# A change to a kernel

A Trainium2 kernel in raw Bass. Each change is traced through the code before it is run; then its result is given, and at the end why.

## The inputs

From the reference program:

~~~python
D_MODEL = 1024
BATCH = 1
SEQ = 512
DEPTH = 1
HEAD_DIM = 64
SCALE = HEAD_DIM ** -0.5
EPS = 1e-6
NEG = -1e30
DIL_PAIRS = ((128, 1), (512, 4), (2048, 16))
N_DIL_GROUPS = len(DIL_PAIRS)
HEADS_A = 8
WIDTH_A = N_DIL_GROUPS * HEADS_A * HEAD_DIM
OUT_A = HEADS_A * HEAD_DIM
ROT_DIM_A = HEAD_DIM // 4
THETA_PARTIAL = 500000.0
HEADS_B_Q = 8
HEADS_B_KV = 2
WIDTH_B_Q = HEADS_B_Q * HEAD_DIM
WIDTH_B_KV = HEADS_B_KV * HEAD_DIM
OUT_B = WIDTH_B_Q
Q_BLOCK = 128
GRID_W = 64
THETA_AXIAL = 10000.0
N_BRANCHES = 2
IN_COLS = 3 * WIDTH_A + WIDTH_B_Q + 2 * WIDTH_B_KV + N_BRANCHES * D_MODEL
N_EXPERTS = 32
TOP_K = 4
D_FF = 1024
SWIGLU_LIMIT = 7.0
SWIGLU_ALPHA = 1.702
EXPERT_BLOCK = 128
DEPTH_2 = 2
CHUNK = 64
NEG_INF = -1e30
N_BRANCH = 3
BR_WIDTH = 512
SGU_BLOCK = 128
SGU_GROUPS = 8
SGU_GROUP_DIM = BR_WIDTH // SGU_GROUPS
MLA_HEADS = 8
MLA_NOPE = 64
MLA_ROPE = 32
MLA_V = 64
MLA_QK = MLA_NOPE + MLA_ROPE
MLA_Q_RANK = 256
MLA_KV_RANK = 128
ROPE_BASE = 10000.0
def setup_inputs(seed=0):
    out = dict(first_inputs(seed))
    for name, value in second_inputs(seed + 1).items():
        if name != "x":
            out[name + "_2"] = value
    return out
def setup_inputs(seed=0):
    import zlib
    import numpy as np
    out = dict(_drawn_inputs(seed))
    spreads = {}
    factors = {'b_gate': 6.055,
     'kn_a': 4.745,
     'qn_b': 3.036,
     'b_gate_up': 3.193,
     'b_down': 3.562,
     'sgu_ln_b_2': 5.314,
     'mla_q_norm_g_2': 5.081,
     'mla_kv_norm_g_2': 3.425}
    for name, (base, spread) in spreads.items():
        noise = np.random.default_rng([zlib.crc32(name.encode()), seed]).standard_normal(out[name].shape)
        drawn = base * np.exp(spread * noise) if base else spread * noise
        out[name] = __import__('jax').numpy.asarray(drawn.astype(out[name].dtype))
    for name, factor in factors.items():
        out[name] = (out[name] * factor).astype(out[name].dtype)
    return out
~~~

## The kernel

This version passes the check below. Parts that the changes do not touch are left out, as marked.

~~~python
from contextlib import ExitStack
import numpy as np
import concourse.bass as bass
from concourse import mybir
P = 128
S = 512
TT = S // P
D = 1024
E = 64
EPS = 1e-6
NEG = -1e30
ATT_SCALE = E ** -0.5
DILATIONS = ((128, 1), (512, 4), (2048, 16))
GRID_W = 64
NE, TOPK = 32, 4
LIMIT, ALPHA = 7.0, 1.702
BS = 96
LPE = -(-S // BS)
WAYS = 1 << 14
PART = -(-WAYS // BS)
# ... lines 21 to 25 left out
I32 = mybir.dt.int32
# ... lines 27 to 29 left out
AX = mybir.AxisListType
# ... lines 31 to 40 left out
HALF = P // 2
# ... lines 42 to 64 left out
        ("ident", np.eye(P)), ("ropeA_c", tiled(ca)), ("ropeA_s", tiled(sa)),
# ... lines 66 to 70 left out
        ("iota_p", np.tile(np.arange(P) * PART, (P, 1))), ("slot1", tiled(np.arange(S * TOPK)) + 1),
# ... lines 72 to 86 left out
def build(nc, A, out):
    ctx = ExitStack()
    with ctx:
        consts = constant_parts()
        AR = ctx.enter_context(nc.sbuf_tensor("arena", [P, 53200], F32))
# ... lines 92 to 97 stand in the diff
        CO = {}
        for n, a in consts:
            CO[n] = off
# ... lines 101 to 107 left out
        SC = off
        PTS = SC + 3072
        QST = PTS + 1536
        SM = QST + 1536
        GROW = SM + 1024
        BIG = GROW + 1536
        LB = BIG + 6144
        POST = MASKA
        def v(o, n, p=P, p0=0):
            return AR[p0:p0 + p, o:o + n]
        def v2(o, a, b, p=P, p0=0):
            return AR[p0:p0 + p, o:o + a * b].rearrange("p (a b) -> p a b", a=a)
        def v3(o, a, b, c, p=P, p0=0):
            return AR[p0:p0 + p, o:o + a * b * c].rearrange("p (a b c) -> p a b c", a=a, b=b)
        def dyn(o, n, p=P, p0=0):
            return AR[p0:p0 + p, bass.ds(o, n)]
        ident = v(CO["ident"], P)
# ... lines 125 to 127 left out
        names = ("ident_in x0_in x1_in x2_in x3_in x_nat x_done post_in gains_in const_in mask_in grow_in norm_sq norm_ms norm_sd norm_h tr tr_free "
# ... lines 129 to 132 left out
                 "slot_in ch0 ch1 ch2 ch3 ch4 ch5 ch_free xt xt_free gu_rdy gu_out act_g sig_g act_rdy rows_out "
                 "y_rdy rsc_rdy tok_rdy scattered all_out bdown_in comb0 comb1 comb2 comb3 gt_rdy x_out "
                 "column_rdy gt_mm row_mm ws_in ws_rdy sgu_mm sgu_seen mla_in raised_mm raised_ev sgu_in ln_sd lat_ms lat_sd lat_rdy "
# ... lines 136 to 149 stand in the diff
        LATER = [n for n in names if n not in FROM_ZERO and n not in FIRST_OF_PE]
        def based(eng, of):
            for n in of:
                eng.sem_inc(SEM[n], BASE)
        def up(count):
            return count + BASE
# ... lines 156 to 158 left out
        V, AC, G, PE = nc.vector, nc.scalar, nc.gpsimd, nc.tensor
# ... lines 160 to 219 left out
        def tr_out(eng, who, c, k, dst, cnt, m=P):
# ... lines 221 to 225 left out
            if who == "act":
                AC.activation(dst, src, ACT.Copy).then_inc(SEM["tr_free"], 1)
            else:
                V.tensor_copy(dst, src).then_inc(SEM["tr_free"], 1)
        def dense_sp(sp, c, k, src, plain=0, quartered=0, done=None):
            D_, F = c.of("D") + plain, c.of("F") + quartered
            M = c.of("M") + (plain if done is None else done)
            for h in range(2):
# ... lines 234 to 242 left out
                sp.dma_start(dst, s_).then_inc(SEM["w0_in" if h == 0 else "w1_in"], 16)
        def dense_pe(pe, c, k, lhsT, kt, ncols, before=None, moving=None, early=None):
            T, L = c.of("T") + k, c.of("L") + k
            for h in range(2):
                pe.wait_ge(SEM["w0_in" if h == 0 else "w1_in"], 16 * L + 16)
# ... lines 248 to 273 left out
        class Quarters:
# ... lines 275 to 279 left out
            def a(self, name):
# ... lines 281 to 283 left out
                th, kh = int(name[1]) - 1, int(name[2]) - 1
# ... lines 285 to 347 left out
            def act(self, act, c, k, f, i, n=512, across=False):
# ... lines 349 to 352 left out
                AC.activation(v(self.parts[i], 2 * w), PS[:, bank, 0:2 * w], ACT.Copy).then_inc(SEM["part_out"], 1)
            def dve(self, dve, c, k, f, i, dst, n=512, across=False):
                F, w = c.of("F") + f, 256 if across else n // 2
                row, col = ((0, 0), (0, 1), (1, 1), (1, 0))[i]
                if across:
                    row, col = col, row
# ... lines 359 to 366 left out
            def gated(self, dve, c, i, gates, merged, begun):
                F = c.of("F")
                row, col = ((0, 0), (0, 1), (1, 1), (1, 0))[i]
# ... lines 370 to 391 left out
        class Norm:
# ... lines 393 to 400 left out
            def lead(self, sp, c):
                sp.dma_start(v(GROW, D), self.gain(c).partition_broadcast(P)).then_inc(SEM["grow_in"], 16)
            def square(self, act, c, tt):
                self.wait_x(act, c, tt)
                AC.activation(self.hb(c)[:, tt], x3[:, tt], ACT.Square, accum_out=self.ss[:, tt:tt + 1]).then_inc(SEM["norm_sq"], 1)
            def root(self, act, c, tt):
                act.wait_ge(SEM["norm_ms"], up(c.of("norm_ms") + tt + 1))
                AC.activation(self.sd[:, tt:tt + 1], self.ss[:, tt:tt + 1], ACT.Sqrt).then_inc(SEM["norm_sd"], 1)
# ... lines 409 to 415 left out
            def scale(self, dve, c, tt, gains=None):
                if tt == 0:
                    dve.wait_ge(SEM["grow_in"], 16 * c.of("grow") + 16)
# ... lines 419 to 441 left out
        def first_norm():
            gains = PS[:, 2:4].rearrange("p a b -> p (a b)")
            def act_(act, c):
                act.wait_ge(SEM["warm"], 1)
# ... lines 446 to 454 left out
            def dve_(dve, c):
                V.memset(v(ONES_ROW, P, 1), 1.0)
                V.memset(v(WARM, 1), 1.0)
                V.drain().then_inc(SEM["warm"], 2)
                dve.wait_ge(SEM["gain_mm"], 1)
# ... lines 460 to 469 left out
            def pe_(pe, c):
                pe.wait_ge(SEM["warm"], 2)
                pe.wait_ge(SEM["grow_in"], 16)
                for h in range(2):
                    last = PE.matmul(PS[:, 2 + h], v(ONES_ROW, P, 1), v(GAIN_ROW + 512 * h, 512, 1), start=True, stop=True)
                last.then_inc(SEM["gain_mm"], 1)
                pe.wait_ge(SEM["ident_in"], 16)
# ... lines 477 to 642 left out
        def constants():
            def sp_(sp, c):
                def tokens(tt):
# ... lines 646 to 660 left out
        def project_first():
            first, inner = qk_tile(0, cfgA, None), qk_tile(0, cfgA, cfgA)
# ... lines 663 to 695 left out
        def attention(a):
# ... lines 697 to 723 left out
            def pe_(pe, c):
# ... lines 725 to 733 left out
                def turn_wide(u):
# ... lines 735 to 737 left out
                    for s in range(2):
                        for q in range(3):
                            for half in range(2):
                                first, n = ((0, P), (P, P), (2 * P, HALF))[q] if half == 0 else ((HALF, P), (HALF + P, P), (0, HALF))[q]
# ... lines 742 to 826 left out
            def act_(act, c):
# ... lines 828 to 833 left out
                def copy(u, some=None):
                    nt = tiles_of[u % TT]
                    act.wait_ge(SEM["pv"], up(c.of("u") + u - 1))
                    for k in some or range(groups_of[u % TT]):
# ... lines 838 to 842 left out
                        AC.activation(v(turn_at(u) + o, n), PS[:, 4 + (c.of("g") + g) % 2, 0:n], ACT.Copy).then_inc(
# ... lines 844 to 950 left out
        def merge_stage(base, WB, GS, nbr, yT, w_branch, w_gate, gate_bias, gb_at, Q, QB_, early=None, by_residue=False):
# ... lines 952 to 975 left out
            def sp_(sp, c0):
                sp_after(sp, c0)
                sp.dma_start(v(gb_at, nbr * D), gate_bias(c0).partition_broadcast(P)).then_inc(SEM["gb_in"], 16)
# ... lines 979 to 1022 left out
            def act_(act, c0):
                for n in range(0, 2):
                    for b in range(nbr):
                        c, cb = at(c0, n, b, 0), at(c0, n, b, 1)
                        def sig(tt):
                            act.wait_ge(SEM["sig_in"], up(c.of("sig") + tt + 1))
                            g = v(GS + 512 * tt if n or b >= over else early(tt), 512)
                            AC.activation(g, g, ACT.Sigmoid).then_inc(SEM["sig_out"], 1)
# ... lines 1031 to 1037 left out
                        gates, branch = Q(c0), branch_of(c0, n, b)
# ... lines 1039 to 1056 left out
            def dve_(dve, c0):
# ... lines 1058 to 1063 left out
                dve.wait_ge(SEM["gb_in"], 16 * c0.of("gb") + 16)
                for n in range(0, 2):
                    for b in range(nbr):
                        c, cb = at(c0, n, b, 0), at(c0, n, b, 1)
                        gates, branch = Q(c0), branch_of(c0, n, b)
# ... lines 1069 to 1113 left out
        def out_stage(mT, turn_last, w_out):
            lead, sp0, pe0 = out_products(mT, turn_last, w_out)
            def sp_(sp, c):
# ... lines 1117 to 1120 left out
                sp.dma_start(v(Y_, D, NE, BS), A["b_down"]).then_inc(SEM["bdown_in"], 16)
                sp.wait_ge(SEM["norm_h"], up(c.of("norm_h") + 4))
                sp.dma_start(H2D.rearrange("(t p) d -> p t d", p=P), norm_ffn.hb(c)).then_inc(SEM["h2_out"], 16)
                sp.wait_ge(SEM["h2_out"], 16)
            def dve_(dve, c0):
                dve.wait_ge(SEM["x_nat"], 16)
# ... lines 1127 to 1141 left out
            def pe_(pe, c):
# ... lines 1143 to 1151 left out
                pe.wait_ge(SEM["slot_in"], 48)
# ... lines 1153 to 1160 left out
        R = SC
        GATES, GT, BT = R + 2560, R + 2624, R + 3200
        WR = R + 3712
        TAB = QST
        FOUND = TAB + 224 + NE * LPE
        KINDS, KEYS, PLACES = FOUND + 9, TAB + 512, TAB + 768
        XG, XT, AT_, GS_, US_, SG_ = HT, HT + 1024, HT + 2048, W + 1024, W + 1536, W + 2048
        Y_, SEL, ONE_E, TOKF, DIAG = (BIG + 24576 + o for o in (0, 1024, 1536, 1664, 1672))
        SUMS = (4, 6, 0, 2)
        LISTS = LPE * NE
        ALLR, ALLT, TOK = W + 2640, W + 2640 + LPE * NE, W + 2600
        BE, BCOL, FEW, LAST = SM + 64, SM + 128, SM + 192, SM + 256
        def weights_in(sp, u, of):
            sp.dma_start(v(BIG + 4096 * u, 4096), of(A["w_experts"], u)).then_inc(SEM[f"ch{u}"], 16)
        def clear_rows(sp):
            sp.wait_ge(SEM["const_in"], 16)
            sp.dma_start(YD.rearrange("(p k) (h n) -> p (k h) n", p=P, h=2),
                         v(CO["zeros"], 512).unsqueeze(1).to_broadcast([P, 32, 512])).then_inc(SEM["cleared"], 16)
# ... lines 1179 to 1182 left out
        def gather(pool, n):
            pool.wait_ge(SEM["tok_rdy"], up(n))
            apart(pool, n)
            G.indirect_dma_start(out=v(XG, D), out_offset=None, in_=H2D,
                                 in_offset=bass.IndirectOffsetOnAxis(ap=v(TOK, 1).bitcast(U32), axis=0),
                                 bounds_check=S - 1, oob_is_err=False).then_inc(SEM["gathered"], 16)
        def router_stage():
            lg, mx, ix, e4, idxf = (v2(R, TT, NE), v2(R + 128, TT, 8), v2(R + 160, TT, 8),
                                    v2(R + 192, TT, 4), v2(R + 208, TT, 4))
            oh = v2(R + 256, 16, NE)
            NOM = R + 1952
            M = v2(NOM + NE, TT, NE)
            tmp = v2(R + 896, 16, NE)
            posd = v2(R + 1408, TT, NE)
            Gm = v2(R + 1536, TT, NE)
# ... lines 1198 to 1204 left out
            gates = v2(GATES, TT, 4)
            def lead(sp, c):
                sp.dma_start(v2(WR, 8, NE), A["w_router"].rearrange("(k p) e -> p k e", p=P)).then_inc(SEM["slot_in"], 16)
                sp.dma_start(brow, A["b_router"].partition_broadcast(P)).then_inc(SEM["slot_in"], 16)
                sp.dma_start(v(BT, 512), A["b_gate_up_T"]).then_inc(SEM["slot_in"], 16)
            def pe_(pe, c):
# ... lines 1211 to 1217 left out
                for a_ in range(16):
                    if a_ % 4 == 0:
                        pe.wait_ge(SEM["addr_rdy"], up(a_ // 4 + 1))
                    last = PE.matmul(PS[:, 0, 0:LISTS], rows_at[:, a_], slots[:, a_].rearrange("p b e -> p (b e)"),
                                     start=(a_ == 0), stop=(a_ == 15))
                last.then_inc(SEM["listed"], 1)
                pe.wait_ge(SEM["gmat_rdy"], up(1))
                for tt in range(TT):
                    PE.transpose(PS[0:NE, 2, tt * P:(tt + 1) * P], Gm[:, tt], ident)
                    last = PE.matmul(PS[BS:P, 3, tt * P:(tt + 1) * P], Gm[:, tt], ident, start=True, stop=True, tile_position=(0, BS))
                last.then_inc(SEM["gt_mm"], 1)
                pe.wait_ge(SEM["kinds_rdy"], up(1))
                PE.matmul(PS[:, 1, 200:202], v(CO["before"], P), v(KINDS, 2), start=True, stop=True)
                PE.matmul(PS[:, 1, 202:204], v(CO["ones"], P), v(KINDS, 2), start=True, stop=True).then_inc(SEM["ranked"], 1)
                pe.wait_ge(SEM["keys_rdy"], up(1))
                PE.matmul(PS[:, 1, 256:384], v(CO["ones"], P), v(KEYS, P), start=True, stop=True).then_inc(SEM["keys_mm"], 1)
                pe.wait_ge(SEM["column_rdy"], up(1))
                for q, col in enumerate((FOUND, FOUND + 4, FOUND + 5)):
                    last = PE.matmul(PS[0:1, 1, 64 * q:64 * q + 64], v(col, 1), v(PLACES, 64), start=True, stop=True)
                last.then_inc(SEM["row_mm"], 1)
            def act_(act, c):
                act.wait_ge(SEM["top_rdy"], up(1))
                AC.activation(e4, e4, ACT.Exp).then_inc(SEM["top_exp"], 1)
                act.wait_ge(SEM["gt_mm"], up(1))
                AC.activation(v(GT, S, NE), PS[0:NE, 2], ACT.Copy)
                AC.activation(v(SEL, S, NE, BS), PS[BS:P, 3], ACT.Copy).then_inc(SEM["gt_rdy"], 1)
# ... lines 1244 to 1249 stand in the diff
                    V.tensor_tensor(lg[:, tt], PS[:, tt, 0:NE], brow, ALU.add)
                    V.drain()
# ... lines 1252 to 1265 left out
                V.tensor_reduce(v(R + 1800, 4), e4, AX.X, ALU.add)
                V.drain()
                V.reciprocal(v(R + 1800, 4), v(R + 1800, 4))
# ... lines 1269 to 1278 stand in the diff
                for tt in range(TT):
                    V.tensor_tensor(tmp[:, 4 * tt:4 * tt + 4], oh[:, 4 * tt:4 * tt + 4],
                                    posd[:, tt].unsqueeze(1).to_broadcast([P, 4, NE]), ALU.mult)
# ... lines 1282 to 1297 left out
                    V.tensor_tensor(rows_at[:, 4 * tt:4 * tt + 4], v(CO["iota_p"], P).unsqueeze(1).to_broadcast([P, 4, P]),
                                    row_f[:, 4 * tt:4 * tt + 4].unsqueeze(2).to_broadcast([P, 4, P]), ALU.is_equal)
                    V.drain().then_inc(SEM["addr_rdy"], 1)
                cnt, nb, cum = v(TAB, NE), v(TAB + 32, NE), v(TAB + 64, NE)
                t1 = v2(TAB + 96, NE, LPE)
                step = v(TAB + 96 + NE * LPE, NE)
                past = v2(TAB + 128 + NE * LPE, 3, NE)
# ... lines 1305 to 1310 stand in the diff
                V.tensor_tensor(t1, cnt.unsqueeze(2).to_broadcast([P, NE, LPE]),
                                v(CO["steps"], LPE).unsqueeze(1).to_broadcast([P, NE, LPE]), ALU.is_gt)
# ... lines 1313 to 1315 left out
                V.tensor_reduce(nb, t1, AX.X, ALU.add)
                V.drain()
                V.tensor_scalar(nb, nb, 1.0, None, ALU.max)
# ... lines 1319 to 1335 stand in the diff
                V.scalar_tensor_tensor(some, row, cum[:, NE - 1:NE], some, ALU.is_lt, ALU.mult)
                V.scalar_tensor_tensor(beyond, row, cum[:, NE - 1:NE], row, ALU.is_ge, ALU.mult)
                V.scalar_tensor_tensor(past[:, 0], cum, row, v(CO["ones"], NE), ALU.is_le, ALU.mult)
# ... lines 1339 to 1357 left out
                V.drain().then_inc(SEM["kinds_rdy"], 1)
                key3, all2, key, whole = v(FOUND + 11, 3), v(FOUND + 14, 2), v(FOUND + 16, 1), v(FOUND + 17, 1).bitcast(I32)
                V.scalar_tensor_tensor(key3[:, 2:3], long, 16.0 / 65536, beyond, ALU.mult, ALU.add)
                dve.wait_ge(SEM["ranked"], up(1))
# ... lines 1362 to 1373 left out
                V.tensor_copy(key, whole)
                V.drain()
                V.tensor_scalar(v(KEYS, P), ident, key, None, ALU.mult)
                V.tensor_scalar(key, key, -8.0, None, ALU.add)
                V.drain().then_inc(SEM["keys_rdy"], 1)
                dve.wait_ge(SEM["keys_mm"], up(1))
                V.tensor_scalar(v(KEYS, P), PS[:, 1, 256:384], key, float(PART), ALU.is_lt, ALU.mult)
                V.drain()
                V.tensor_reduce(key, v(KEYS, P), AX.X, ALU.add)
                V.drain()
# ... lines 1384 to 1391 stand in the diff
                for u in range(0, 1):
                    weights_in(sp, u, lambda w, i: w[0, i])
            def pool_(pool, c):
# ... lines 1395 to 1397 left out
                pool.wait_ge(SEM["h2_out"], 16)
# ... lines 1399 to 1409 left out
        def expert_stage():
# ... lines 1411 to 1414 left out
            def column(at, col):
                return AR[:, bass.ds(col + at, 1)].bitcast(I32)
            J = MAXBLK + 2
            HB, QB = P // 2, P // 4
            def last_block(eng):
                return eng.value_load(v(LAST, 1, 1).bitcast(I32), min_val=NE - 1, max_val=MAXBLK - 1)
# ... lines 1421 to 1429 stand in the diff
                        free = 12 * j + 2 * u + 2
                        sp.wait_ge(SEM["ch_free"], up(free))
# ... lines 1432 to 1434 left out
                for tt in range(TT):
                    sp.wait_ge(SEM["ch_free"], up(12 * final + 2 * tt + 14))
# ... lines 1437 to 1439 left out
                sp.wait_ge(SEM["act_rdy"], up(2 * final + 2))
                apart(sp, 2 * final + 2)
# ... lines 1442 to 1448 stand in the diff
                def gather_T(n, free=0):
                    pe.wait_ge(SEM["gathered"], 16 * n)
                    apart(pe, 16 * n)
                    for q in range(8):
                        last = PE.transpose(PS[:, 4 + q // 4, (q % 4) * P:(q % 4 + 1) * P], xg[:, q * P:(q + 1) * P], ident)
                        if q == 0 and free:
# ... lines 1455 to 1463 stand in the diff
                    apart(pe, j + 1)
                    def arrived(q):
                        pe.wait_ge(SEM[f"ch{q}"], 16 * j + 16)
                        apart(pe, 16 * j + 16)
                    def products(h, ks):
                        for k in ks:
                            for s in range(2):
                                last = PE.matmul(PS[HB * s:HB * (s + 1), 4 + h], xT[:, k, 0:HB], gate_up(2 * h + s, k),
                                                 start=(k == 0), stop=(k == 7))
                        return last
# ... lines 1474 to 1480 left out
                    def turn_products(h, more):
# ... lines 1482 to 1488 left out
                        if more:
                            for f in range(2):
                                for s in range(2):
                                    half = slice(HB * s, HB * (s + 1))
                                    to = PS[:, 2 * h + s].rearrange("p (a f t) -> p f a t", a=2, f=2)
                                    last = PE.transpose(to[:, f, :, HB:BS], v(GV_ + 256 * h + f * P, P, HB, HB * s),
                                                        ident[half, half])
                        last.then_inc(SEM["gu_rdy"], 1)
# ... lines 1497 to 1503 stand in the diff
                            if f % 4 == 0:
                                pe.wait_ge(SEM["act_rdy"], up(2 * j + 1 + f // 4))
# ... lines 1506 to 1517 left out
                    def rows_of_block(more):
                        for h in range(2):
                            for kh in range(2):
                                ks = range(4 * kh, 4 * kh + 4)
                                arrived(2 * h + kh)
                                if h and kh:
                                    turn_products(0, more)
                                last = products(h, ks)
                                if more:
                                    last = more_products(h, ks)
                                last.then_inc(SEM["ch_free"], 2)
                        turn_products(1, more)
                        gather_T(j + 2)
                        down(more)
                    with pe.If(few > 0):
# ... lines 1533 to 1539 stand in the diff
                    for n in range(2):
                        last = PE.matmul(PS[:, SUMS[tt] + n], v(SEL + P * tt, P), v(Y_ + 512 * n, 512), start=start, stop=True)
                    last.then_inc(SEM["comb_mm"], 1)
                def two_rows(tt):
                    pe.wait_ge(SEM["diag_rdy"], up(1))
# ... lines 1545 to 1549 left out
                last_rows(0, True)
                last_rows(1, True)
                for tt in (2, 3):
# ... lines 1553 to 1559 stand in the diff
                    apart(act, n)
                    AC.activation(v(XT, D), PS[:, 4:6].rearrange("p a b -> p (a b)"), ACT.Copy).then_inc(SEM["xt_free"], 1)
                copy_T(1)
                with act.Fori(0, final + 1) as j:
                    few = entry(act, FEW, j, 1)
                    def gate(h):
                        act.wait_ge(SEM["act_g"], up(2 * j + h + 1))
                        apart(act, 2 * j + h + 1)
                        AC.activation(v(SG_, 512), v(GS_, 512), ACT.Sigmoid, scale=ALPHA).then_inc(SEM["sig_g"], 1)
# ... lines 1569 to 1588 left out
                                last = AC.activation(v(Y_ + 256 * g, 256, QB, HB), PS[QB * g:QB * (g + 1), 7 - g // 2, 0:256], ACT.Copy)
                        last.then_inc(SEM["y_rdy"], 1)
                    with act.If(few > 0):
# ... lines 1592 to 1622 stand in the diff
                        dve.wait_ge(SEM["gathered"], 16 * j + 32)
                        apart(dve, 16 * j + 32)
                        V.tensor_copy(tok, column(ALLT, after))
                        V.drain().then_inc(SEM["tok_rdy"], 1)
                    for h in range(2):
                        g, u, s_ = v2(GS_, 4, P), v2(US_, 4, P), v2(SG_, 4, P)
                        def bias(o):
                            return v(BCUR + o + 4 * h, 4).unsqueeze(2).to_broadcast([P, 4, P])
                        dve.wait_ge(SEM["gu_rdy"], up(2 * j + h + 1))
                        apart(dve, 2 * j + h + 1)
                        V.tensor_tensor(g, PS[:, 2 * h].rearrange("p (f t) -> p f t", f=4), bias(0), ALU.add)
                        V.drain()
                        V.tensor_scalar(g, g, LIMIT, None, ALU.min).then_inc(SEM["act_g"], 1)
                        V.tensor_tensor(u, PS[:, 2 * h + 1].rearrange("p (f t) -> p f t", f=4), bias(8), ALU.add)
                        V.drain()
                        V.tensor_scalar(u, u, LIMIT, -LIMIT, ALU.min, ALU.max)
                        V.drain()
                        V.scalar_tensor_tensor(v(US_, 512), v(US_, 512), 1.0, v(GS_, 512), ALU.add, ALU.mult)
                        V.drain()
                        dve.wait_ge(SEM["sig_g"], up(2 * j + h + 1))
                        apart(dve, 2 * j + h + 1)
                        V.tensor_tensor(v(AT_ + 512 * h, 512), v(US_, 512), v(SG_, 512), ALU.mult)
                        V.drain().then_inc(SEM["act_rdy"], 1)
                    if not ends:
                        dve.wait_ge(SEM["rows_out"], up(j))
                        apart(dve, j)
                        V.tensor_copy(rsc, column(ALLR, here)).then_inc(SEM["rsc_rdy"], 1)
                with dve.Fori(0, final) as j:
# ... lines 1651 to 1657 stand in the diff
                def next_rows(n):
                    pool.wait_ge(SEM["xt"], up(n - 1))
                    apart(pool, n - 1)
# ... lines 1661 to 1675 left out
                pool.wait_ge(SEM["cleared"], 16)
# ... lines 1677 to 1683 left out
                pool.wait_ge(SEM["gathered"], final * 16 + 32)
                apart(pool, final * 16 + 32)
            return Stage({}, sp=sp_, pe=pe_, act=act_, dve=dve_, pool=pool_, fenced=False)
        def combine_stage():
            def dve_(dve, c):
                for tt in range(TT):
                    dve.wait_ge(SEM[f"comb{tt}"], 16)
                    weighted_rows(tt, range(4 if tt < 2 else 2))
                    dve.wait_ge(SEM["comb_mm"], up(tt + 1))
# ... lines 1693 to 1740 left out
        def sgu_stage():
# ... lines 1742 to 1744 left out
            def sp_(sp, c):
                sp.wait_ge(SEM["norm_h"], up(c.of("norm_h")))
                l = c.of("layer")
                sp.dma_start(v(POST, D), A["post_g_2"][bass.ds(l, 1)].rearrange("o w -> (o w)").partition_broadcast(P)).then_inc(
# ... lines 1749 to 1751 left out
                sp.dma_start(v2(WS, 8, P), A["sgu_w_T"][bass.ds(l, 1)].rearrange("o s g t -> s (o g) t")).then_inc(SEM["ws_in"], 16)
                sp.dma_start(v(ROW, 1024), A["sgu_ln"][bass.ds(l, 1)].rearrange("o w -> (o w)").partition_broadcast(P)).then_inc(SEM["ws_in"], 16)
                sp.dma_start(v(SM + 32, 8), A["sgu_b_T"][bass.ds(l, 1)].rearrange("o t g -> t (o g)")).then_inc(SEM["ws_in"], 16)
# ... lines 1755 to 1763 left out
            def act_(act, c):
# ... lines 1765 to 1777 left out
                AC.activation(st[:, 4:8], st[:, 4:8], ACT.Sqrt).then_inc(SEM["ln_sd"], 1)
# ... lines 1779 to 1835 left out
        def latent_stages():
# ... lines 1837 to 1841 left out
            def sp_(sp, c):
                sp_after(sp, c)
                sp.dma_start(v2(UQ, 2, 768), uq(c).rearrange("(k p) n -> p k n", p=P)).then_inc(SEM["mla_in"], 16)
                sp.dma_start(v(UKV, 1024), ukv(c)).then_inc(SEM["mla_in"], 16)
                sp.dma_start(v(LROW, 384), A["mla_norms"][bass.ds(c.of("layer"), 1)].rearrange("o w -> (o w)").partition_broadcast(P)).then_inc(
                    SEM["bdown_in"], 16)
                sp0(sp, c)
            def act_(act, c):
# ... lines 1850 to 1859 left out
                AC.activation(st, st, ACT.Sqrt).then_inc(SEM["lat_sd"], 1)
# ... lines 1861 to 1865 left out
                for tt in range(TT):
# ... lines 1867 to 1870 left out
                    AC.activation(v(CKVT + tt * P, P), PS[:, 4 + tt, 256:384], ACT.Copy).then_inc(SEM["tr_free"], 1)
# ... lines 1872 to 1909 left out
            def pe2(pe, c):
                layer = c.of("layer")
                pe.wait_ge(SEM["mla_in"], 32 * layer + 32)
# ... lines 1913 to 1926 left out
            def act2(act, c):
                layer = c.of("layer")
                for n in range(4):
                    for tt in range(TT):
                        act.wait_ge(SEM["raised_mm"], up(raised_unit(layer, n, tt)))
                        if n < 2:
# ... lines 1933 to 1935 left out
                            AC.activation(dst[:, :, 32:96], src[:, :, 0:64], ACT.Copy).then_inc(SEM["raised_ev"], 1)
                        else:
                            AC.activation(v3(KV, TT, 8, 160)[:, tt, 4 * n - 8:4 * n - 4, 32:160],
                                          PS[:, tt].rearrange("p (h e) -> p h e", h=4), ACT.Copy).then_inc(SEM["raised_ev"], 1)
# ... lines 1940 to 1972 left out
            def z_sp(sp, c):
                sp_after(sp, c)
                src = w2(c).rearrange("(k p) n -> p k n", p=P)[:, :, bass.ds(4000, 512)]
                sp.dma_start(v2(QM, 6, 512), src[:, 0:6]).then_inc(SEM["fill_w"], 16)
                sp.dma_start(v2(QST + 512, 2, 512), src[:, 6:8]).then_inc(SEM["fill_w"], 16)
            z_fill = {"tiles": (0, 1, 2, 3), "units": ((2, 5), (6, 9), (10, 12), (13, 15)), "counts": {"fw": 2, "z_out": 4},
                      "ready": lambda pe, c: pe.wait_ge(SEM["fill_w"], 16 * c.of("fw") + 32),
# ... lines 1980 to 2148 left out
        block = ctx.enter_context(nc.Block())
# ... lines 2150 to 2332 left out
~~~

## The check

Each version is built for the chip and then run in the instruction-level simulator with its race detector on. The run must end, and the outputs must be finite and agree with the reference within bounds. A version can fail by a data race, a semaphore race, a deadlock, NaN or inf, wrong values, a read of memory that it has not written, or a refusal by the build. The simulator fills memory that was never written with NaN and refuses most reads of bytes that still belong to an earlier tile.

## Change 1, to the kernel above

~~~diff
--- before.py
+++ after.py
@@ -92,6 +92,7 @@
         PS = ctx.enter_context(nc.psum_tensor("banks", [P, 8, 512], F32))
         H2D = nc.dram_tensor("h2_rows", [S, D], F32, kind="Internal").ap()
         NEAR_V = nc.dram_tensor("near_values", [S, 512], F32, kind="Internal").ap()
+        GATES_T = nc.dram_tensor("gates_of_experts", [NE, S], F32, kind="Internal").ap()
         YD = nc.dram_tensor("expert_rows", [S * TOPK, D], F32, kind="Internal").ap()
         X, HT, W, CON = 0, 4096, 8192, 12288
         off = CON
@@ -136,14 +137,15 @@
                  "bias_rows0 bias_rows1 seen post_sq post_ms post_sd "
                  "part_mm part_out mixed_w mixed_h v_sum lat_sq z_sig "
                  "warm gain_mm "
-                 "cleared diag_rdy one_rdy share_mm sel_made comb_mm "
+                 "cleared diag_rdy sel_made comb_mm "
                  "kinds_rdy ranked keys_rdy keys_mm "
                  "near_out near_in "
+                 "first_rdy gates_out share_in "
                  "fill_w fill_mm z_out "
                  "pe_done act_done dve_done pool_done").split()
         SEM = {n: ctx.enter_context(nc.semaphore(n)) for n in names}
         BASE = 16
-        FROM_ZERO = set("near_out near_in warm gain_mm cleared fill_w ident_in mla_in x0_in x1_in x2_in x3_in x_nat post_in gains_in const_in mask_in grow_in w0_in w1_in wb0_in wb1_in h2_out gb_in gathered slot_in ch0 ch1 ch2 "
+        FROM_ZERO = set("gates_out share_in near_out near_in warm gain_mm cleared fill_w ident_in mla_in x0_in x1_in x2_in x3_in x_nat post_in gains_in const_in mask_in grow_in w0_in w1_in wb0_in wb1_in h2_out gb_in gathered slot_in ch0 ch1 ch2 "
                         "ch3 ch4 ch5 scattered bdown_in comb0 comb1 comb2 comb3 x_out ws_in bias_rows0 "
                         "bias_rows1 seen pe_done act_done dve_done pool_done".split())
         FIRST_OF_PE = ("w0_free mixed_w part_mm mm tr_free norm_h part_out ev mixed_h tr norm_sd norm_ms norm_sq qk_ready").split()
@@ -1244,6 +1246,8 @@
             def dve_(dve, c):
                 dve.wait_ge(SEM["slot_in"], 48)
                 V.memset(v(NOM, NE), 0.0)
+                V.memset(v(BE, 1, 1), 0.0)
+                V.memset(v(BCOL, 1, 1), 0.0)
                 oh4 = v3(R + 256, TT, 4, NE)
                 for tt in range(TT):
                     dve.wait_ge(SEM["logit_mm"], up(tt + 1))
@@ -1269,10 +1273,6 @@
                 V.drain()
                 V.tensor_tensor(gates, e4, v(R + 1800, 4).unsqueeze(2).to_broadcast([P, TT, 4]), ALU.mult)
                 V.drain()
-                V.tensor_tensor(tmp, oh, v(GATES, 16).unsqueeze(2).to_broadcast([P, 16, NE]), ALU.mult)
-                V.drain()
-                V.tensor_reduce(Gm, v3(R + 896, TT, 4, NE).rearrange("p t k e -> p t e k"), AX.X, ALU.add)
-                V.drain().then_inc(SEM["gmat_rdy"], 1)
                 dve.wait_ge(SEM["pos_mm"], up(1))
                 V.tensor_scalar(posd, PS[:, 1, 0:TT * NE].rearrange("p (t e) -> p t e", t=TT), float(PART), None, ALU.mult)
                 V.drain()
@@ -1305,6 +1305,19 @@
                 found = v(FOUND, 3)
                 bef, stf, left = (v(FOUND + q, 1) for q in range(3))
                 of, few, row = v(FOUND + 4, 1), v(FOUND + 5, 1), v(FOUND + 6, 1)
+                def rows_of_lists(first, n):
+                    nobody, found_, rows_, tokens = (v(o + first, n) for o in (R + 1856, R + 512, ALLR, ALLT))
+                    V.tensor_scalar(nobody, PS[:, 0, first:first + n], 0.0, float(1 << 20), ALU.is_equal, ALU.mult)
+                    V.drain()
+                    V.scalar_tensor_tensor(found_, PS[:, 0, first:first + n], -1.0, nobody, ALU.add, ALU.add)
+                    V.drain()
+                    V.tensor_copy(rows_.bitcast(I32), found_)
+                    V.drain()
+                    V.tensor_scalar(tokens.bitcast(I32), rows_.bitcast(I32), 2, None, ALU.logical_shift_right)
+                    V.drain()
+                dve.wait_ge(SEM["listed"], up(1))
+                rows_of_lists(0, 1)
+                V.tensor_copy(v(TOK, 1).bitcast(I32), v(ALLT, 1).bitcast(I32)).then_inc(SEM["tok_rdy"], 1)
                 V.tensor_copy(cnt, PS[:, 1, 128:160])
                 V.tensor_scalar(row, v(CO["slot1"], 1), -1.0, 0.25, ALU.add, ALU.mult)
                 V.drain()
@@ -1319,17 +1332,14 @@
                 V.drain()
                 V.tensor_tensor_scan(cum, v(CO["ones"], NE), nb, 0.0, ALU.mult, ALU.add)
                 V.drain()
-                nobody = v(R + 256, LISTS)
-                dve.wait_ge(SEM["listed"], up(1))
-                V.tensor_scalar(nobody, PS[:, 0, 0:LISTS], 0.0, float(1 << 20), ALU.is_equal, ALU.mult)
-                V.drain()
-                V.scalar_tensor_tensor(v(R + 512, LISTS), PS[:, 0, 0:LISTS], -1.0, nobody, ALU.add, ALU.add)
-                V.drain()
-                V.tensor_copy(v(ALLR, LISTS).bitcast(I32), v(R + 512, LISTS))
-                V.drain()
-                V.tensor_scalar(v(ALLT, LISTS).bitcast(I32), v(ALLR, LISTS).bitcast(I32), 2, None, ALU.logical_shift_right)
-                V.drain()
-                V.tensor_copy(v(TOK, 1).bitcast(I32), v(ALLT, 1).bitcast(I32)).then_inc(SEM["tok_rdy"], 1)
+                V.tensor_scalar(v(FEW, 1, 1).bitcast(I32), cnt[0:1, 0:1], float(P // 2), None, ALU.is_le)
+                V.tensor_scalar(v(LAST, 1, 1).bitcast(I32), cum[0:1, NE - 1:NE], -1.0, None, ALU.add)
+                V.drain().then_inc(SEM["first_rdy"], 1)
+                rows_of_lists(1, LISTS - 1)
+                V.tensor_tensor(tmp, oh, v(GATES, 16).unsqueeze(2).to_broadcast([P, 16, NE]), ALU.mult)
+                V.drain()
+                V.tensor_reduce(Gm, v3(R + 896, TT, 4, NE).rearrange("p t k e -> p t e k"), AX.X, ALU.add)
+                V.drain().then_inc(SEM["gmat_rdy"], 1)
                 some, beyond = v(FOUND + 8, 1), v(FOUND + 18, 1)
                 V.tensor_scalar(some, row, 0.0, None, ALU.is_gt)
                 V.drain()
@@ -1384,8 +1394,7 @@
                 V.tensor_scalar(v(PLACES, 64), v(CO["iota_p"], 64), key, None, ALU.is_equal)
                 V.drain().then_inc(SEM["column_rdy"], 1)
                 dve.wait_ge(SEM["row_mm"], up(1))
-                V.tensor_copy(v(BE, 192, 1).bitcast(I32), PS[0:1, 1, 0:192])
-                V.tensor_scalar(v(LAST, 1, 1).bitcast(I32), cum[0:1, NE - 1:NE], -1.0, None, ALU.add)
+                V.tensor_copy(v2(BE, 3, 64, 1).bitcast(I32)[:, :, 1:64], PS[0:1, 1, 0:192].rearrange("p (a b) -> p a b", a=3)[:, :, 1:64])
                 V.drain().then_inc(SEM["table_rdy"], 1)
             def sp_(sp, c):
                 sp.wait_ge(SEM["tr"], up(c.of("tr")))
@@ -1421,9 +1430,14 @@
             def entry(eng, at, j, hi):
                 return eng.value_load(AR[0:1, bass.ds(j + at, 1)].bitcast(I32), min_val=0, max_val=hi)
             def sp_(sp, c):
+                sp.wait_ge(SEM["gt_rdy"], up(1))
+                sp.dma_start(GATES_T, v(GT, S, NE)).then_inc(SEM["gates_out"], 16)
                 sp.wait_ge(SEM["table_rdy"], up(1))
                 norm_pre.lead(sp, c)
                 final = last_block(sp)
+                e_last = entry(sp, BE, final, NE - 1)
+                sp.wait_ge(SEM["gates_out"], 16)
+                sp.dma_start(v(SEL, S, BS), GATES_T[bass.ds(e_last, 1)].rearrange("o t -> (o t)").partition_broadcast(BS)).then_inc(SEM["share_in"], 16)
                 with sp.Fori(1, final + 1) as j:
                     e = entry(sp, BE, j, NE - 1)
                     for u in range(6):
@@ -1442,7 +1456,7 @@
                 sp.wait_ge(SEM["gathered"], 16 * final + 32)
                 apart(sp, 16 * final + 32)
             def pe_(pe, c):
-                pe.wait_ge(SEM["table_rdy"], up(1))
+                pe.wait_ge(SEM["first_rdy"], up(1))
                 final = last_block(pe)
                 for _ in range(12):
                     PE.nop().then_inc(SEM["ch_free"], 1)
@@ -1455,9 +1469,6 @@
                             last.then_inc(SEM["ch_free"], free)
                     last.then_inc(SEM["xt"], 1)
                 gather_T(1)
-                pe.wait_ge(SEM["one_rdy"], up(1))
-                pe.wait_ge(SEM["gt_rdy"], up(1))
-                PE.matmul(PS[:, 7], v(ONE_E, P, NE), v(GT, S, NE), start=True, stop=True).then_inc(SEM["share_mm"], 1)
                 with pe.Fori(0, final + 1) as j:
                     few = entry(pe, FEW, j, 1)
                     pe.wait_ge(SEM["xt_free"], up(j + 1))
@@ -1497,7 +1508,6 @@
                     def down(more):
                         pe.wait_ge(SEM["y_rdy"], up(j))
                         apart(pe, j)
-                        pe.wait_ge(SEM["sel_made"], up(1))
                         for f in range(8):
                             if f % 4 == 0:
                                 arrived(4 + f // 4)
@@ -1533,7 +1543,9 @@
                         rows_of_block(False)
                     with pe.Else():
                         rows_of_block(True)
+                    pe.wait_ge(SEM["table_rdy"], up(1))
                 pe.wait_ge(SEM["bdown_in"], 16)
+                pe.wait_ge(SEM["sel_made"], up(1))
                 pe.wait_ge(SEM["y_rdy"], up(final + 1))
                 apart(pe, final + 1)
                 def last_rows(tt, start):
@@ -1553,7 +1565,7 @@
                     two_rows(tt)
                     last_rows(tt, False)
             def act_(act, c):
-                act.wait_ge(SEM["table_rdy"], up(1))
+                act.wait_ge(SEM["first_rdy"], up(1))
                 final = last_block(act)
                 def copy_T(n):
                     act.wait_ge(SEM["xt"], up(n))
@@ -1592,31 +1604,33 @@
                         rows_of_block(False)
                     with act.Else():
                         rows_of_block(True)
+                    act.wait_ge(SEM["table_rdy"], up(1))
                 AC.activation(v(SM + 320, 1), ident[:, 0:1], ACT.Sqrt)
             def dve_(dve, c):
                 final = last_block(dve)
-                e_last, here_last = entry(dve, BE, final, NE - 1), entry(dve, BCOL, final, LISTS - 1)
-                V.tensor_copy(v(ONE_E, P, NE), dyn(e_last + CO["ident"], 1, NE).to_broadcast([NE, P])).then_inc(SEM["one_rdy"], 1)
-                V.tensor_copy(v(TOKF, 1, BS), column(ALLT, here_last)[0:BS])
-                V.drain()
-                for tt in range(TT):
-                    V.tensor_scalar(v(TOKF + 1 + tt, 1, BS), v(TOKF, 1, BS), float(PART), float(-P * PART * tt), ALU.mult, ALU.add)
-                V.drain()
-                dve.wait_ge(SEM["share_mm"], up(1))
-                for tt in range(TT):
-                    last = V.scalar_tensor_tensor(v(SEL + P * tt, P, BS), v(CO["iota_p"], P, BS), v(TOKF + 1 + tt, 1, BS),
-                                                  PS[0:BS, 7, P * tt:P * tt + P], ALU.is_equal, ALU.mult)
-                last.then_inc(SEM["sel_made"], 1)
                 dve.wait_ge(SEM["gathered"], 16)
                 V.tensor_copy(tok, column(ALLT, entry(dve, BCOL, 1, LISTS - 1))).then_inc(SEM["tok_rdy"], 1)
-                for i in range(4):
-                    V.tensor_scalar(v(DIAG + P * i, P), ident, v(GATES + 8 + 4 * (i // 2) + 2 + i % 2, 1), None, ALU.mult)
-                V.drain().then_inc(SEM["diag_rdy"], 1)
+                def last_gates():
+                    here_last = entry(dve, BCOL, final, LISTS - 1)
+                    V.tensor_copy(v(TOKF, 1, BS), column(ALLT, here_last)[0:BS])
+                    V.drain()
+                    for tt in range(TT):
+                        V.tensor_scalar(v(TOKF + 1 + tt, 1, BS), v(TOKF, 1, BS), float(PART), float(-P * PART * tt), ALU.mult, ALU.add)
+                    V.drain()
+                    dve.wait_ge(SEM["share_in"], 16)
+                    for tt in range(TT):
+                        last = V.scalar_tensor_tensor(v(SEL + P * tt, P, BS), v(CO["iota_p"], P, BS), v(TOKF + 1 + tt, 1, BS),
+                                                      v(SEL + P * tt, P, BS), ALU.is_equal, ALU.mult)
+                    last.then_inc(SEM["sel_made"], 1)
+                    for i in range(4):
+                        V.tensor_scalar(v(DIAG + P * i, P), ident, v(GATES + 8 + 4 * (i // 2) + 2 + i % 2, 1), None, ALU.mult)
+                    V.drain().then_inc(SEM["diag_rdy"], 1)
                 def block(j, ends):
                     e = entry(dve, BE, j, NE - 1)
                     V.tensor_copy(v(BCUR, 16), dyn(BT + e * 16, 16))
                     if ends:
                         V.drain()
+                        last_gates()
                     else:
                         here = entry(dve, BCOL, j, LISTS - 1)
                         after = entry(dve, BCOL, j + 2, LISTS - 1)
@@ -1651,7 +1665,7 @@
                     block(j, False)
                 block(final, True)
             def pool_(pool, c):
-                pool.wait_ge(SEM["table_rdy"], up(1))
+                pool.wait_ge(SEM["first_rdy"], up(1))
                 G.memset(v(Y_, D, BS), 0.0)
                 G.drain()
                 final = last_block(pool)
~~~

### Trace

1. Hunks in order.
- New DRAM buffer GATES_T [32, 512].
- Semaphores: `one_rdy` and `share_mm` go; `first_rdy`, `gates_out`, `share_in` come, the last two from zero.
- Router DVE: memsets of BE[0] and BCOL[0]. The block that builds Gm from `oh` leaves its early place.
- New `rows_of_lists(first, n)`: PSUM bank 0, scratch R+1856 and R+512, ALLR, ALLT; called for column 0.
- FEW[0] and LAST written early, `first_rdy`; then `rows_of_lists(1, LISTS - 1)`, then the Gm block and `gmat_rdy`.
- The table copy covers columns 1 to 63 only.
- Expert SP: GT to GATES_T, then one row broadcast into SEL rows 0..95.
- PE, ACT and Pool start on `first_rdy`; PE and ACT wait `table_rdy` at the end of each trip. The share matmul into bank 7 goes; PE's `sel_made` wait moves behind the loop.
- DVE: the last block's gates move into `last_gates`, run in `block(final, True)`.

2. Early table entries. BE = SM+64, BCOL = SM+128, FEW = SM+192, LAST = SM+256. Is column 0 of each written before use? BE[0] and BCOL[0] are 0.0, whose bits are integer 0. FEW[0] is `cnt <= 64` through an int32 output. The later copy takes `[:, :, 1:64]`, SM+65..127, 129..191 and 193..255, so column 0 stays. Block 0 being expert 0 with list 0 agrees with the prefetch `w[0, 0]` and with TOK taken from ALLT column 0. LAST comes from `cum`, drained after the scan. These writes precede `V.drain().then_inc(SEM["first_rdy"], 1)`.

3. Entries for j >= 1. At j = 0 PE and ACT read only FEW[0] after `first_rdy`; before j = 1 each passes `wait_ge(SEM["table_rdy"], up(1))`. SP waits `table_rdy` before its first entry. DVE makes the table itself and comes to the expert stage after it. Pool's loop is mostly left out.

4. Deadlock around the moved `gmat_rdy`? PE order: `listed`, wait `gmat_rdy`, transposes, wait `kinds_rdy`. DVE order: wait `listed`, `first_rdy`, `gmat_rdy`, `kinds_rdy`. The orders agree. SP waits `gt_rdy` from router ACT, which needs only `gt_mm`. DVE's `share_in` needs only SP's two DMAs. No cycle shows in the printed lines.

5. Gate DMAs. GT rows 0..31 are written by ACT before `gt_rdy`; SP waits that. The second DMA reads GATES_T after `gates_out >= 16`, the full increment the Trainium skill's DMA page asks for between dependent DMAs. SEL rows 0..95 are disjoint from ACT's `v(SEL, S, NE, BS)`, rows 96..127. DVE reads after `share_in`; PE reads SEL after `sel_made`, which covers `gt_rdy` through SP's chain. The shape is right: [96, 512] against one row of 512 broadcast 96 times.

6. Scratch of `rows_of_lists`. LPE = ceil(512/96) = 6 and LISTS = 192.
- `nobody`: R+1856..R+2047. NOM is R+1952..1983 and M is R+1984..2111, so it covers NOM and part of M. Any PE reads of M issued before the list matmuls are done by `listed`, since matmuls complete in program order. No printed line reads M later.
- `found_`: R+512..R+703. The one-hots are `oh = v2(R + 256, 16, NE)`, R+256..R+767. These overlap: rows 8..13 of `oh` (256/32 = 8, 448/32 = 14) lie under `found_`.

7. Is `oh` dead by then? In the old order yes: `V.tensor_tensor(tmp, oh, ...)` and the reduce into Gm came before `posd`, and the list scratch at R+256 and R+512 followed much later. In the new order the sequence on DVE is:
- `rows_of_lists(0, 1)` writes R+512, element (8, 0) of `oh`;
- `rows_of_lists(1, LISTS - 1)` writes R+513..R+703, the rest of rows 8..13;
- `V.tensor_tensor(tmp, oh, v(GATES, 16)...)` then reads all 16 rows.
Each step is separated by a drain, so the product certainly meets the list values. No printed line between restores `oh`; the `nobody` scratch was moved off it, `found_` was not.

8. Values. `found_` is (bank 0 value - 1) + nobody. An empty slot gives 0 - 1 + 1048576 = 1048575; a filled one gives its slot number, at most 2047. There are 192 lists of 96 usable places and 2048 entries, so most places hold 1048575. For tt = 2 all four rows (8..11) are replaced; for tt = 3 rows 12 and 13 are. Rows 0..7, 14 and 15 stay one-hot. Gm[:, 2, e] becomes the sum of four gates times mostly 1048575, and since the gates sum to 1 it is about 1e6 for most experts, where a gate or 0 belongs.

9. Where it lands. Gm is transposed into bank 2 (GT) and bank 3 (SEL rows 96..127). `last_rows` multiplies SEL by Y_, whose rows 96..127 hold `b_down`, so tokens 256..511 gain bias terms about a million times too large. GT also feeds the last block's gates through GATES_T, so those are wrong too. All numbers are finite, around 1e6, and their squares are about 1e12, far below fp32 overflow; no NaN follows.

10. Is it a race as well? Writer and reader are both DVE with drains between, so it is ordered and merely wrong.

11. PSUM bank 1. DVE reads `PS[0:1, 1, 0:192]` after `row_mm`, while PE may now enter block 0 on `first_rdy` and `turn_products(0)` writes banks 0 and 1. What orders that write behind `table_rdy`? Its waits and the loads of ch1 to ch3 for block 0 are in left-out lines. This remains possible, not shown.

12. Banks 2 and 3: ACT's router copies stand before `copy_T(1)` on ACT, and PE waits `xt_free` before its block, so those reads are ordered. Bank 7 lost a writer and its reader. `sel_made` behind the loop still precedes every printed use of SEL.

13. Weighing. The overwritten one-hot rows are certain on every schedule and reach tokens 256..511 with huge finite errors. The bank 1 ordering is a lesser possibility resting on unseen lines. The forecast is a run that ends with finite outputs far from the reference.

Verdict before the run: it gives wrong values (chance of passing: 4 in 100).

### Result

The version failed with a data race.

~~~text
PsumBankConflict: PSUM bank conflict (core 0): PE WRITE(banks) and the earlier DVE READ(banks) both use PSUM bank 1, partitions 0-31, and nothing orders them: the earlier instruction is DVE instruction #960 and engine PE is only synchronized with DVE instructions through #959.
Prior Instruction I-12890 : DVE TensorCopy wait:S[row_mm]>=17 out=[dt.int32@arena_set+23159:[[53200, 1], [64, 3], [1, 63]]] in=[dt.float32@banks_set+513:[[4096, 1], [64, 3], [1, 63]]] 
Current Instruction I-3755 :  PE Matmult out=[dt.float32@banks_set+512:[[4096, 128], [1, 64]]] in=[dt.float32@arena_set+3417152:[[53200, 64], [1, 64]], dt.float32@arena_set+3411968:[[53200, 64], [1, 128]]] start_tensor_calc=True stop_tensor_calc=True is_transpose=True tile_size=(64, 128) tile_position=(64, 0) 
~~~

## Trying a fix

Step 11 names the race: PE's (64, 0) transpose from `turn_products(0, more)` writes bank 1 without waiting for DVE #960, the table copy after `row_mm`. Steps 6 and 7 name another fault: `found_` overwrites `oh`. PE needs `table_rdy` before that turn; `found_` fits in `tmp`, dead until the gate product.

~~~diff
--- before.py
+++ after.py
@@ -1307,5 +1307,5 @@
                 of, few, row = v(FOUND + 4, 1), v(FOUND + 5, 1), v(FOUND + 6, 1)
                 def rows_of_lists(first, n):
-                    nobody, found_, rows_, tokens = (v(o + first, n) for o in (R + 1856, R + 512, ALLR, ALLT))
+                    nobody, found_, rows_, tokens = (v(o + first, n) for o in (R + 1856, R + 896, ALLR, ALLT))
                     V.tensor_scalar(nobody, PS[:, 0, first:first + n], 0.0, float(1 << 20), ALU.is_equal, ALU.mult)
                     V.drain()
@@ -1532,4 +1532,5 @@
                                 arrived(2 * h + kh)
                                 if h and kh:
+                                    pe.wait_ge(SEM["table_rdy"], up(1))
                                     turn_products(0, more)
                                 last = products(h, ks)
~~~

The table copy now completes before PE writes bank 1, while the earlier products can still start on `first_rdy`. DVE needs no expert work for `table_rdy`, so no cycle appears. The list scratch becomes R+896..R+1087, clear of `oh` at R+256..R+767, and the gate product overwrites it afterwards. The left-out `more_products` and block buffers may still hide a conflict, but a pass is the likelier result. Chance of passing: 80 in 100.

The patched version passed the check.

The pass confirms the two hunks together. They cure both overlaps; neither was tested alone, and the patched version was not run on a chip. PE may still do the products before that turn without the table; the turn, and all that stands behind it on PE, now follow `table_rdy`. The wait `pe.wait_ge(SEM["table_rdy"], up(1))` at the end of each trip is now redundant and could go. That `tmp` is free for the list scratch rests partly on left-out lines.

## Why change 1 failed

The rule comes from the PSUM page of the Trainium skill: two engines may not touch one bank and quadrant unless something orders them. Before the change the `table_rdy` wait at the start of PE's expert stage gave that order.

The second rule is that scratch may not lie on data still to be read. The old code built Gm before it filled the list scratch.

A chip has no arbiter: the page gives `PSUM_COLLISION` and wrong reads if the accesses overlap, and a late copy would read what the transposes left as indices. How often the timing meets was not run.

The trace in hindsight. Step 11 found the place and asked the right question, then stopped at "This remains possible, not shown", and step 13 put it below the scratch overlap. A forecast of the first failure had to follow DVE's signals. From the copy to the end of block 0, the printed DVE signals are `table_rdy`, then `tok_rdy` and the block's own `act_g`, `act_rdy` and `rsc_rdy`. PE's printed waits meet `table_rdy` after `rows_of_block`, the next gather in `gather_T(j + 2)`, after `turn_products(1, more)`, and `act_rdy` in `down`. All lie behind the transposes of `turn_products(0, more)`. Of the printed waits, only the `ch` loads could still have carried an order.

Steps 6 and 7 describe a second overlap that the printed addresses support. The failing run stopped at the race and never compared values, and the patched version removes both, so no run shows the wrong values themselves.

Step 8 is too even: row 8 holds each expert's first list, which averages at most 2048/32 = 64 filled places, so much of it is slot numbers. The sums stay huge through the emptier lists.

To carry over. When a stage's opening wait is replaced by an earlier semaphore, list every PSUM bank the stage reads or writes and find, for each last access by another engine to the same bank and quadrant, a signal that follows that access and a wait that holds the stage's first access until the signal has come.
